# A change to a kernel

A Trainium2 kernel in Tile for eight cores. Each change is traced through the code before it is run; then its result is given, and at the end why.

## The inputs

From the reference program:

~~~python
D_MODEL = 1024
BATCH = 1
SEQ = 1024
DEPTH = 1
MIX_WIDTH = D_MODEL
SGU_GROUPS = 4
SGU_CH = D_MODEL // 8
SGU_WIDTH = SGU_GROUPS * SGU_CH
CHUNK = 128
DIFF_HEADS = 4
DIFF_QK_DIM = D_MODEL // 16
DIFF_V_DIM = 2 * DIFF_QK_DIM
DIFF_QK_WIDTH = DIFF_HEADS * 2 * DIFF_QK_DIM
DIFF_WIDTH = DIFF_HEADS * DIFF_V_DIM
Q_BLOCK = 128
IN_WIDTH = 2 * SGU_WIDTH + 2 * DIFF_QK_WIDTH + DIFF_WIDTH
MEM_LEN = 256
MEM_HEADS = 4
MEM_HEAD_DIM = D_MODEL // MEM_HEADS
MEM_WIDTH = MEM_HEADS * MEM_HEAD_DIM
N_GROUPS = 4
EXPERTS_PER_GROUP = 8
N_EXPERTS = N_GROUPS * EXPERTS_PER_GROUP
TOP_K = 2
D_EXPERT = D_MODEL // 2
EXPERT_BLOCK = 128
RMS_EPS = 1e-6
LN_EPS = 1e-5
kernel_name = "hymba_sgu_diffattn_alibi_memxattn_hmoe"
~~~

The reference program's inputs, by name, type and shape, before any split over the cores:

~~~text
x: bfloat16 [1, 1024, 1024]
mem: bfloat16 [1, 256, 1024]
norm_mix: bfloat16 [1, 1024]
w_in: bfloat16 [1, 1024, 2560]
sgu_ln_g: bfloat16 [1, 4, 128]
sgu_ln_b: bfloat16 [1, 4, 128]
sgu_w: bfloat16 [1, 4, 128, 128]
sgu_b: bfloat16 [1, 4, 128]
lambda_q1: bfloat16 [1, 64]
lambda_k1: bfloat16 [1, 64]
lambda_q2: bfloat16 [1, 64]
lambda_k2: bfloat16 [1, 64]
diff_subln: bfloat16 [1, 128]
w_out: bfloat16 [1, 1024, 1024]
norm_xq: bfloat16 [1, 1024]
norm_mem: bfloat16 [1, 1024]
w_q_mem: bfloat16 [1, 1024, 1024]
w_kv_mem: bfloat16 [1, 1024, 2048]
w_o_mem: bfloat16 [1, 1024, 1024]
norm_ffn: bfloat16 [1, 1024]
w_router_group: bfloat16 [1, 1024, 4]
b_router_group: bfloat16 [1, 4]
w_router_expert: bfloat16 [1, 1024, 32]
b_router_expert: bfloat16 [1, 32]
w_gate: bfloat16 [1, 32, 1024, 512]
w_up: bfloat16 [1, 32, 1024, 512]
w_down: bfloat16 [1, 32, 512, 1024]
norm_final: bfloat16 [1024]
~~~

## The kernel

This version passes the check below. Parts that the changes do not touch are left out, as marked.

~~~python
import numpy as np
import concourse.bass as bass
import concourse.tile as tile
from concourse import mybir
from contextlib import ExitStack
from concourse.replica_groups import get_cc_xor_peer_info
F32 = mybir.dt.float32
BF = mybir.dt.bfloat16
F16 = mybir.dt.float16
I32 = mybir.dt.int32
ACT = mybir.ActivationFunctionType
ALU = mybir.AluOpType
AX = mybir.AxisListType
ENG = mybir.EngineType
G8 = [list(range(8))]
C = 24
C0 = 16
C1 = C - C0
A2A = "R p S f -> S p R f"
# ... lines 20 to 23 left out
    with tc.manual_schedule(engines={ENG.PE, ENG.Activation, ENG.DVE, ENG.Pool, ENG.SP}):
        body(tc, ins, outs)
def body(tc, ins, outs):
    nc = tc.nc
    pid_sp = nc.sync.partition_id()
    pid_pl = nc.gpsimd.partition_id()
    with ExitStack() as es:
        cst = es.enter_context(tc.sbuf_pool(name="cst", bufs=1))
        wts = es.enter_context(tc.sbuf_pool(name="wts", bufs=1))
# ... lines 33 to 35 left out
        pA = esA.enter_context(tc.sbuf_pool(name="pA", bufs=1))
        def k4(shape, dt, name):
            return pA.tile(shape, dt, tag="k4", bufs=4, name=name)
        def ps(shape=(128, 512), dt=F32):
            return psp.tile(list(shape), dt, tag="ps", bufs=8, name="pst")
        def small(shape, dt=F32, name="sm"):
            return act.tile(list(shape), dt, name=name)
        def load(dst, src, after=None, **kw):
            d = nc.sync.dma_start(out=dst, in_=src, **kw)
            if after is not None:
                tc.add_manual_dep(d.ins, after.ins.name,
                                  mybir.DependencyInfo(mybir.DependencyClass.Sync, mybir.DependencyReason.DATA), reason="pace")
            return d
        dummy = cst.tile([128, 1], F32, name="dummy")
        def mark():
            return nc.gpsimd.memset(dummy[:], 0.0)
        def bigw(name):
            return wts.tile([128, 8, 1024], BF, tag="bigw", bufs=4, name=name)
        def w8(name, shape):
            return wts.tile(shape, BF, tag="w8", bufs=3, name=name)
# ... lines 56 to 59 left out
        w_in = ins["w_in"][0].rearrange("(k p) n -> p k n", p=128)
        w_qk = bigw("w_qk")
        gl = cst.tile([29, 128], BF, name="gl")
        sgw = wts.tile([128, 4, 128], BF, name="sgw")
        lng = pA.tile([128, 512], BF, name="lng")
        lnb = pA.tile([128, 512], BF, name="lnb")
# ... lines 66 to 78 left out
        w_uv = bigw("w_uv")
        mem = k4([128, 2, 1024], BF, "mem")
        load(mem[:], ins["mem"][0].rearrange("(m p) d -> p m d", p=128))
        w_kv = wts.tile([128, 8, 256], BF, name="w_kv")
# ... lines 83 to 88 stand in the diff
        tabd = nc.inline_tensor(tab, name="core_table")
        pc = cst.tile([128, 4], F32, name="pc")
        nc.gpsimd.dma_start(out=pc[:], in_=tabd[bass.ds(pid_pl, 1), :].rearrange("a b -> (a b)").partition_broadcast(128))
        idf = cst.tile([128, 128], F32, name="idf")
        nc.gpsimd.memset(idf[:], 1.0)
        nc.gpsimd.affine_select(out=idf[:], in_=idf[:], compare_op=ALU.is_equal, fill=0.0, base=0,
# ... lines 95 to 97 left out
        idb = cst.tile([128, 128], BF, name="idb")
        nc.vector.tensor_copy(idb[:], idf[:])
        idh = cst.tile([128, 128], F16, name="idh")
        nc.vector.tensor_copy(idh[:], idf[:])
        def powm(out, in_, eps):
# ... lines 103 to 109 stand in the diff
            for _ in range(n):
                nc.tensor.matmul(p[:, :w], wz[:, 0:128], wz[:, :w], start=True, stop=True)
        junk = act.tile([128, 1024], BF, name="junk")
        def sq(src, n, ms):
            nc.scalar.activation(junk[:, :src.shape[-1]], src, ACT.Square, scale=float(n) ** -0.5, accum_out=ms)
        def mm(out, pairs, start=True, stop=True, chk=False):
            n = len(pairs)
            for i, (l, r) in enumerate(pairs):
                nc.tensor.matmul(out, l, r, start=(start and i == 0), stop=(stop and i == n - 1), skip_group_check=chk)
        def split(hi, lo, src):
            nc.scalar.copy(hi, src)
            nc.vector.tensor_tensor(out=lo, in0=src, in1=hi, op=ALU.subtract)
# ... lines 122 to 130 stand in the diff
                    k = 4 * q + j
                    gsplit(out[0][:, k], out[1][:, k], pp[j % 2][:, 128 * (j // 2):128 * (j // 2) + 128], g[:, k:k + 1])
        def hilo(name):
# ... lines 134 to 141 stand in the diff
        warm(30)
        pg = ps((128, 1024), BF)
        nc.tensor.transpose(pg[:, 0:8], gmx[:], idb[0:8, 0:8])
        gTm = cst.tile([128, 8], F32, name="gTm")
        nc.vector.tensor_copy(gTm[:], pg[:, 0:8])
        ms = small([128, 1], name="msx")
        sq(x[:], 1024, ms[:])
        powm(ms[:], ms[:], 1e-6)
# ... lines 150 to 155 stand in the diff
        nc.vector.tensor_copy(bias[:], ioi[:])
        nc.vector.tensor_scalar(out=bias[:], in0=bias[:], scalar1=pc[:, 0:1], scalar2=None, op0=ALU.mult)
        nc.gpsimd.affine_select(out=bias[:, 896:1024], in_=bias[:, 896:1024], compare_op=ALU.is_ge, fill=-1e30,
                                base=0, pattern=[[-1, 128]], channel_multiplier=1)
        tri = cst.tile([128, 128], BF, name="tri")
# ... lines 161 to 168 stand in the diff
                for b, (p, off) in enumerate(((pq, 0), (pk, 512))):
                    for h in range(4):
                        nc.tensor.matmul(p[:, 128 * h:128 * h + 128], w_qk[:, k, off + 128 * h:off + 128 * h + 128], hT[t][:, k],
                                         start=(k == 0 and t == 0 and h == 0), stop=(k == 7 and t == 1 and h == 3),
                                         skip_group_check=True)
# ... lines 174 to 177 left out
        g_mem, g_xq, g_ffn = gT[:, 0:8], gT[:, 8:16], gT[:, 16:24]
        sgbT = gT[:, 25:29]
# ... lines 180 to 187 stand in the diff
                nc.scalar.activation(hi, src, ACT.Copy, scale=sc)
                nc.vector.scalar_tensor_tensor(out=lo, in0=src, scalar=sc, in1=hi, op0=ALU.mult, op1=ALU.subtract)
        Q = pA.tile([128, 8, 128], BF, name="Q")
# ... lines 191 to 194 left out
        with tc.collective(replica_groups=G8, shared_outs=[Q[:], K[:], KL[:], V[:], KV[:]], sems=3) as cc:
            s_qk, s_v, s_kv = cc.sems
            qh, ql, kh, kl = qk
# ... lines 198 to 206 stand in the diff
            pv = p[:].rearrange("p (h d) -> p h d", h=4)
            nc.scalar.copy(vd[:, 0::2, 0], pv)
            nc.vector.tensor_tensor(out=vd[:, 0::2, 1], in0=pv, in1=vd[:, 0::2, 0], op=ALU.subtract)
            nc.vector.tensor_copy(vd[:, 1::2], vd[:, 0::2])
            cc.remote_dma_broadcast_einops(V[:].rearrange("p r a d -> p r (a d)"), vd[:].rearrange("p r a d -> p r (a d)"),
# ... lines 212 to 230 stand in the diff
                p = ps()
                mm(p[:], [(hT[i][:, k], w_uv[:, k, 512 - 512 * n:1024 - 512 * n]) for k in range(8) for i in range(2)])
                nc.scalar.activation((gv[:].rearrange("p g c -> p (g c)"), uu[:])[n], p[:], ACT.Gelu)
            osend = [None]
            st = {}
            def S(i):
# ... lines 237 to 240 left out
                for c in range(nch):
# ... lines 242 to 244 left out
                    mm(p[:, :w], [(Q[:, i], K[:, kb]), (Q[0:64, i], KL[:, kb])])
                    nc.vector.tensor_tensor_reduce(out=sb[:, 512 * c:512 * c + w], in0=p[:, :w],
                                                   in1=bias[:, 1024 - nk + 512 * c:1024 - nk + 512 * c + w],
# ... lines 248 to 254 stand in the diff
            def T(i):
                pr, sm = st[i]
                nk = (i + 1) * 128
                pT = ps((128, 1024), F16)
                for b in range(i + 1):
                    nc.tensor.transpose(pT[:, 128 * b:128 * b + 128], pr[:, 128 * b:128 * b + 128], idh[:])
# ... lines 261 to 268 stand in the diff
                if i == 7:
                    osend[0] = pA.tile([128, 8, 128], F32, tag="mo", bufs=2, name="osend")
                po = ps((128, 128))
                mm(po[:], [(pts[:, 128 * b:128 * b + 128], V[:, b, a]) for b in range(i + 1) for a in range(2)])
                nc.scalar.activation(osend[0][:, i], po[:], ACT.Copy, scale=co[:])
            def mem_norm(dgs):
                for q in range(2):
                    pp = ps(), ps()
# ... lines 277 to 301 left out
            def sgu_w():
                pw = ps((128, 1024), BF)
                for g in range(4):
                    nc.tensor.transpose(pw[:, 128 * g:128 * g + 128], sgw[:, g], idb[:])
                nc.scalar.copy(wsT[:].rearrange("p g t -> p (g t)"), pw[:, :512])
                nc.gpsimd.affine_select(out=wsT[:], in_=wsT[:], compare_op=ALU.is_ge, fill=0.0, base=0,
                                        pattern=[[0, 4], [1, 128]], channel_multiplier=-1)
            mv = small([128, 4, 2], name="mv")
            lr = small([128, 4], name="lr")
            def sgu_stats():
                st6 = small([128, 4, 6], name="st6")
                for g in range(4):
                    nc.vector.bn_stats(out=st6[:, g], in_=gv[:, g])
                    nc.vector.bn_aggr(out=mv[:, g], in_=st6[:, g])
                nc.gpsimd.tensor_copy(lr[:], mv[:, :, 1])
                powm(lr[:], lr[:], 1e-5)
            def sgu_ln():
                for g in range(4):
                    nc.vector.tensor_scalar(out=gv[:, g], in0=gv[:, g], scalar1=mv[:, g, 0:1], scalar2=lr[:, g:g + 1],
                                            op0=ALU.subtract, op1=ALU.mult)
                nc.gpsimd.tensor_tensor(out=vnf, in0=vnf, in1=lng[:], op=ALU.mult)
                nc.gpsimd.tensor_tensor(out=vnf, in0=vnf, in1=lnb[:], op=ALU.add)
            def sgu_mm():
# ... lines 325 to 329 left out
                for g in range(4):
                    sl = slice(128 * g, 128 * g + 128)
                    nc.vector.scalar_tensor_tensor(out=ao[:, sl], in0=p[:, sl], scalar=sgbT[:, g:g + 1], in1=uu[:, sl],
                                                   op0=ALU.add, op1=ALU.mult)
            cT = hilo("cT")
            def a_T():
                p = ps()
# ... lines 337 to 350 stand in the diff
            ld = small([128, 2], name="ld")
            nc.vector.tensor_reduce(out=ld[:], in_=lp[:], axis=AX.X, op=ALU.add)
            le = small([128, 2], name="le")
            nc.scalar.activation(le[:], ld[:], ACT.Exp)
            lam = small([128, 1], name="lam")
            nc.vector.tensor_tensor(out=lam[:], in0=le[:, 0:1], in1=le[:, 1:2], op=ALU.subtract)
            nc.vector.tensor_scalar(out=lam[:], in0=lam[:], scalar1=0.2, scalar2=pc[:, 2:3], op0=ALU.add, op1=ALU.mult)
# ... lines 358 to 380 stand in the diff
        T(2)
        S(0)
        P(2)
        T(1)
# ... lines 385 to 411 stand in the diff
        WE = {}
        def load_expert(e, after=None):
            wgu = bigw("wgu")
            wd = w8("wd", [128, 4, 1024])
            for t, d in ((wgu[:, :, 0:512], wg_d), (wgu[:, :, 512:1024], wu_d), (wd[:], wd_d)):
                load(t, d[bass.ds(pid_sp * 4 + e, 1)].rearrange("o p k f -> p (o k) f"), after=after)
            WE[e] = (wgu, wd)
        load_expert(0)
        px = ps(), ps()
# ... lines 421 to 438 stand in the diff
            for n in range(2):
# ... lines 440 to 447 stand in the diff
            return o, r
        xT = hilo("xT")
# ... lines 450 to 453 left out
        qT = hilo("qT")
        oT = (pA.tile([128, 8, 128], BF, tag="qk", bufs=4, name="oTh"), pA.tile([128, 8, 128], BF, tag="qk", bufs=4, name="oTl"))
# ... lines 456 to 468 stand in the diff
            for R in (2 * hd, 2 * hd + 1):
                prs += [(qT[0][:, R], KV[:, R, 0]), (qT[0][:, R], KV[:, R, 1]), (qT[1][:, R], KV[:, R, 0])]
# ... lines 471 to 484 left out
        def mD(hd):
            p = ps((128, 256))
            for j in range(2):
                R = 2 * hd + j
                mm(p[:, 128 * j:128 * j + 128],
                   [(KV[:, R, 2 + a, 128 * m:128 * m + 128], mpT[:, 2 * hd + m]) for m in range(2) for a in range(2)])
            sl = slice(2 * hd, 2 * hd + 2)
            split(oT[0][:, sl], oT[1][:, sl], p[:].rearrange("p (j t) -> p j t", j=2))
        def mE(hd):
            for n in range(2):
                sl = slice(512 * n, 512 * n + 512)
# ... lines 496 to 508 stand in the diff
        mB(3)
        mC(2)
# ... lines 511 to 517 left out
        mE(2)
        tT = hilo("tT")
# ... lines 520 to 532 stand in the diff
        nc.vector.tensor_scalar(out=gmask[:, :, 0], in0=lg[:, 0:4], scalar1=gm[:], scalar2=-1e30, op0=ALU.is_lt, op1=ALU.mult)
        el = small([128, 4, 8], name="el")
        nc.vector.tensor_tensor(out=el[:], in0=lg[:, 4:36].rearrange("p (g e) -> p g e", g=4),
                                in1=gmask[:].broadcast_to([128, 4, 8]), op=ALU.add)
        elf = el[:].rearrange("p g e -> p (g e)")
        m8 = small([128, 8], name="m8")
# ... lines 539 to 579 stand in the diff
        gsum = small([128, 1], name="gsum")
        nc.scalar.activation(gex[:], lg[:, 0:4], ACT.Exp, bias=gneg[:], accum_out=gsum[:])
        dl = small([128, 1], name="dl")
# ... lines 583 to 595 left out
        W = small([128, 32], name="W")
        nc.vector.tensor_scalar(out=W[:], in0=oh1[:], scalar1=w1[:], scalar2=None, op0=ALU.mult)
        nc.vector.scalar_tensor_tensor(out=W[:], in0=oh2[:], scalar=w2[:], in1=W[:], op0=ALU.mult, op1=ALU.add)
        Wv = W[:].rearrange("p (r e) -> p e r", e=4)
# ... lines 600 to 659 stand in the diff
                mm(pc_[n][:], [(cm0[:, e], y0r[:, e, sl])], start=(e == 0), stop=False)
            for n in range(2):
# ... lines 662 to 707 stand in the diff
~~~

## The check

Each version is built for the chip and then run in the instruction-level simulator with its race detector on. The run must end, and the outputs must be finite and agree with the reference within bounds. A version can fail by a data race, a semaphore race, a deadlock, NaN or inf, wrong values, a read of memory that it has not written, or a refusal by the build. The simulator fills memory that was never written with NaN and refuses most reads of bytes that still belong to an earlier tile. Tile gives a tile its slot at its first write; tiles of one tag take their slots in the order in which the code first writes them, while other ready work may be reordered; a deadlock over slots is found when the kernel is built. The race detector takes semaphore waits and drains, with what follows from them, as order. Queue order serves between TensorE's matmuls and transposes, except in the row-tile case below; on another engine it does not order a compute instruction's write after an earlier compute instruction's read, whatever the distance. It also counts as data races, when nothing orders them, two engines on one PSUM bank and 32-partition quadrant, reads included; two matmuls from different row tiles of one tiling mode into one bank and quadrant; and two Pool instructions in which different Q7 cores both read or both write the same 16 partitions, the cores being counted from each operand's start partition. A wait on an engine's compute instruction covers its earlier compute instructions. Most reads of SBUF or PSUM bytes last written under another tensor's name are refused, padding included.

## Change 1, to the kernel above

~~~diff
--- before.py
+++ after.py
@@ -83,6 +83,11 @@
         wkv_d = ins["w_kv_mem"][0].rearrange("(k p) n -> p k n", p=128)
         load(w_kv[:, :, 0:128], wkv_d[:, :, bass.ds(pid_sp * 128, 128)])
         load(w_kv[:, :, 128:256], wkv_d[:, :, bass.ds(pid_sp * 128 + 1024, 128)])
+        load(sgw[:], ins["sgu_w"][0].rearrange("g t s -> t g s"))
+        load(lng[:], ins["sgu_ln_g"][0].rearrange("g c -> (g c)").partition_broadcast(128))
+        load(lnb[:], ins["sgu_ln_b"][0].rearrange("g c -> (g c)").partition_broadcast(128))
+        load(w_uv[:, 0:4], w_in[:, 0:4, 0:1024])
+        load(w_uv[:, 4:8], w_in[:, 4:8, 0:1024])
         tab = np.zeros((8, 4), np.float32)
         for c in range(8):
             tab[c] = [2.0 ** (-2.0 * (c // 2 + 1)), 1.0 - c % 2, float(c % 2), 0.0]
@@ -103,7 +108,7 @@
             n = out.free_size() if callable(out.free_size) else out.free_size
             nc.gpsimd.tensor_scalar(out=out, in0=in_, scalar1=eps, scalar2=None, op0=ALU.add)
             nc.gpsimd.tensor_tensor(out=out, in0=out, in1=mhalf[:, 0:n], op=ALU.pow)
-        wz = cst.tile([128, 512], BF, name="wz")
+        wz = cst.tile([128, 128], BF, name="wz")
         nc.gpsimd.memset(wz[:], 0.0)
         def warm(n, w=128):
             p = ps()
@@ -122,9 +127,11 @@
         def gsplit(hi, lo, src, g):
             nc.scalar.activation(hi, src, ACT.Copy, scale=g)
             nc.vector.scalar_tensor_tensor(out=lo, in0=src, scalar=g, in1=hi, op0=ALU.mult, op1=ALU.subtract)
-        def banked(out, make, g):
+        def banked(out, make, g, mid=None):
             for q in range(2):
                 pp = ps(), ps()
+                if q and mid:
+                    mid()
                 for j in range(4):
                     make(4 * q + j, pp[j % 2][:, 128 * (j // 2):128 * (j // 2) + 128])
                 for j in range(4):
@@ -134,8 +141,8 @@
             return (act.tile([128, 8, 128], BF, tag="hlh", bufs=2, name=name + "h"),
                     act.tile([128, 8, 128], BF, tag="hll", bufs=2, name=name + "l"))
         def diag(r, name):
-            dh = pA.tile([128, 128], BF, tag="dh", bufs=2, name=name + "h")
-            dl = pA.tile([128, 128], BF, tag="dl", bufs=2, name=name + "l")
+            dh = pA.tile([128, 128], BF, tag="dh", bufs=3, name=name + "h")
+            dl = pA.tile([128, 128], BF, tag="dl", bufs=3, name=name + "l")
             nc.vector.tensor_scalar(out=dh[:], in0=idf[:], scalar1=r, scalar2=None, op0=ALU.mult)
             nc.vector.scalar_tensor_tensor(out=dl[:], in0=idf[:], scalar=r, in1=dh[:], op0=ALU.mult, op1=ALU.subtract)
             return dh[:], dl[:]
@@ -150,6 +157,9 @@
         dg = diag(ms[:], "dgx")
         hT = hilo("hT")
         banked(hT, lambda k, p: mm(p, [(x[:, 128 * k:128 * k + 128], d) for d in dg]), gTm)
+        mm_ = small([128, 2], name="msm")
+        for m in range(2):
+            sq(mem[:, m], 1024, mm_[:, m:m + 1])
         ioi = k4([128, 1024], I32, "ioi")
         nc.gpsimd.iota(ioi[:], pattern=[[1, 1024]], base=-896, channel_multiplier=-1)
         bias = pA.tile([128, 1024], F32, name="bias")
@@ -161,8 +171,12 @@
         nc.gpsimd.memset(tri[:], 1.0)
         nc.gpsimd.affine_select(out=tri[:], in_=tri[:], compare_op=ALU.is_gt, fill=0.0, base=0,
                                 pattern=[[1, 128]], channel_multiplier=-1)
+        onesb = cst.tile([128, 128], BF, name="onesb")
+        nc.gpsimd.memset(onesb[:], 1.0)
         ioc_i = cst.tile([128, C], I32, name="ioc_i")
         nc.gpsimd.iota(ioc_i[:], pattern=[[1, C]], base=0, channel_multiplier=0)
+        powm(mm_[:], mm_[:], 1e-6)
+        dgm = [diag(mm_[:, m:m + 1], "dgm%d" % m) for m in range(2)]
         pq, pk = ps(), ps()
         for k in range(8):
             for t in range(2):
@@ -180,8 +194,8 @@
         gsub = cst.tile([128, 1], F32, name="gsub")
         nc.vector.tensor_scalar(out=gsub[:], in0=gT[:, 24:25], scalar1=0.8, scalar2=None, op0=ALU.mult)
         qk = [pA.tile([64, 8, 128], BF, tag="qk", bufs=4, name="qk%d" % i) for i in range(4)]
-        for b, p in ((0, pq), (2, pk)):
-            for s in range(2):
+        for s in range(2):
+            for b, p in ((0, pq), (2, pk)):
                 src = p[64 * s:64 * s + 64].rearrange("p (h t) -> p h t", h=4)
                 hi, lo = qk[b][:, s::2], qk[b + 1][:, s::2]
                 sc = 0.125 if b == 0 else 1.0
@@ -198,9 +212,6 @@
             for o, i in ((Q[0:64], qh), (K[0:64], kh), (K[64:128], kh), (Q[64:128], ql), (KL[:], kl)):
                 cc.remote_dma_broadcast_einops(o, i[:], remote_sem=s_qk, rearrange=A2A)
             cc.wait_inc(s_qk, 80, acquire=[Q[:], K[:], KL[:]])
-            m_qk = mark()
-            load(w_uv[:, 0:4], w_in[:, 0:4, 0:1024], after=m_qk)
-            load(w_uv[:, 4:8], w_in[:, 4:8, 0:1024])
             vd = pA.tile([128, 8, 2, 128], BF, tag="vo", name="vd")
             p = ps()
             mm(p[:], [(hT[i][:, k], w_v[:, k]) for k in range(8) for i in range(2)])
@@ -212,19 +223,12 @@
                                            remote_sem=s_v, rearrange=A2A)
             cc.wait_inc(s_v, 16, acquire=[V[:]])
             m_v = mark()
-            load(sgw[:], ins["sgu_w"][0].rearrange("g t s -> t g s"), after=m_v)
-            load(lng[:], ins["sgu_ln_g"][0].rearrange("g c -> (g c)").partition_broadcast(128))
-            load(lnb[:], ins["sgu_ln_b"][0].rearrange("g c -> (g c)").partition_broadcast(128))
             w_out = bigw("w_out")
             wo_d = ins["w_out"][0].rearrange("(k p) n -> p k n", p=128)
-            load(w_out[:, 0:4], wo_d[:, 0:4])
+            load(w_out[:, 0:4], wo_d[:, 0:4], after=m_v)
             load(w_out[:, 4:8], wo_d[:, 4:8])
-            mm_ = small([128, 2], name="msm")
             mnh = pA.tile([128, 8, 256], BF, tag="mo", bufs=2, name="mnh")
             mnl = pA.tile([128, 8, 256], BF, tag="mo", bufs=2, name="mnl")
-            for m in range(2):
-                sq(mem[:, m], 1024, mm_[:, m:m + 1])
-            powm(mm_[:], mm_[:], 1e-6)
             gv = pA.tile([128, 4, 128], F32, name="gv")
             uu = pA.tile([128, 512], F32, name="uu")
             def gate(n):
@@ -248,7 +252,7 @@
                                                    scale=1.0, scalar=-3e38, op0=ALU.add, op1=ALU.max, accum_out=mxs[:, c:c + 1])
                 nmx = small([128, 1], name="nmx%d" % i)
                 nc.vector.tensor_reduce(out=nmx[:], in_=mxs[:, :nch], axis=AX.X, op=ALU.max, negate=True)
-                pr = pA.tile([128, 1024], F16, tag="pr", bufs=3, name="pr")
+                pr = pA.tile([128, 1024], F16, tag="pr", bufs=2, name="pr")
                 sm = small([128, 1], name="smx%d" % i)
                 nc.scalar.activation(pr[:, :nk], sb[:, :nk], ACT.Exp, bias=nmx[:], accum_out=sm[:])
                 st[i] = [pr, sm]
@@ -261,8 +265,7 @@
                 pts = pA.tile([128, 1024], F16, tag="pts", bufs=2, name="pts")
                 nc.vector.tensor_copy(pts[:, :nk], pT[:, :nk])
                 co = small([128, 1], name="co%d" % i)
-                nc.vector.reciprocal(co[:], sm[:])
-                nc.vector.tensor_tensor(out=co[:], in0=co[:], in1=sgn[:], op=ALU.mult)
+                nc.vector.tensor_tensor(out=co[:], in0=sgn[:], in1=sm[:], op=ALU.divide)
                 st[i] = [pts, co]
             def P(i):
                 pts, co = st[i]
@@ -337,14 +340,17 @@
                 for j in range(4):
                     nc.tensor.transpose(p[:, 128 * j:128 * j + 128], ao[:, 128 * j:128 * j + 128], idf[:])
                 split(cT[0][:, 0:4], cT[1][:, 0:4], p[:].rearrange("p (j t) -> p j t", j=4))
-            mem_norm([diag(mm_[:, m:m + 1], "dgm%d" % m) for m in range(2)])
+            mem_norm(dgm)
+            gate(0)
+            sgu_w()
             mem_k()
+            sgu_stats()
             mem_v()
             cc.remote_dma_broadcast_einops(KV[:].rearrange("p r a d -> p r (a d)"), kvs[:].rearrange("p a d -> p (a d)"),
                                            remote_sem=s_kv, repeat="R p f -> S p R f")
             cc.wait_inc(s_kv, 16, acquire=[KV[:]])
             m_kv = mark()
-            gate(0)
+            sgu_ln()
             gate(1)
             lp = small([128, 2, 64], name="lp")
             nc.vector.tensor_tensor(out=lp[:], in0=lamv[:, 0::2], in1=lamv[:, 1::2], op=ALU.mult)
@@ -358,23 +364,21 @@
             sgn = small([128, 1], name="sgn")
             nc.vector.tensor_tensor(out=sgn[:], in0=pc[:, 1:2], in1=lam[:], op=ALU.subtract)
             S(7)
+            sgu_mm()
             S(6)
-        sgu_w()
-        sgu_stats()
+        a_T()
         T(7)
         S(5)
         P(7)
         T(6)
         S(4)
         P(6)
-        sgu_ln()
         T(5)
         S(3)
         P(5)
         T(4)
         S(2)
         P(4)
-        sgu_mm()
         T(3)
         S(1)
         P(3)
@@ -385,27 +389,28 @@
         T(0)
         P(1)
         P(0)
-        a_T()
         w_q = bigw("w_q")
         wq_d = ins["w_q_mem"][0].rearrange("(k p) n -> p k n", p=128)
         load(w_q[:, 0:4], wq_d[:, 0:4], after=m_kv)
         load(w_q[:, 4:8], wq_d[:, 4:8])
+        w_o = bigw("w_o")
+        wom_d = ins["w_o_mem"][0].rearrange("(k p) n -> p k n", p=128)
+        load(w_o[:, 0:4], wom_d[:, 0:4])
+        load(w_o[:, 4:8], wom_d[:, 4:8])
         orecv = pA.tile([128, 8, 128], F32, tag="vo", name="orecv")
         with tc.collective(replica_groups=G8, shared_outs=[orecv[:]], sems=1) as cc:
             (recv,) = cc.sems
             cc.remote_dma_broadcast_einops(orecv[:], osend[0][:], remote_sem=recv, rearrange=A2A)
             cc.wait_inc(recv, 16, acquire=[orecv[:]])
             m_o = mark()
-        w_o = bigw("w_o")
-        wom_d = ins["w_o_mem"][0].rearrange("(k p) n -> p k n", p=128)
-        load(w_o[:, 0:4], wom_d[:, 0:4], after=m_o)
-        load(w_o[:, 4:8], wom_d[:, 4:8])
         brt = cst.tile([128, 36], BF, name="brt")
-        load(brt[:, 0:4], ins["b_router_group"][0].partition_broadcast(128))
+        load(brt[:, 0:4], ins["b_router_group"][0].partition_broadcast(128), after=m_o)
         load(brt[:, 4:36], ins["b_router_expert"][0].partition_broadcast(128))
         w_r = wts.tile([128, 8, 36], BF, name="w_r")
         load(w_r[:, :, 0:4], ins["w_router_group"][0].rearrange("(k p) n -> p k n", p=128))
         load(w_r[:, :, 4:36], ins["w_router_expert"][0].rearrange("(k p) n -> p k n", p=128))
+        gffr = cst.tile([128, 1024], BF, name="gffr")
+        load(gffr[:], ins["norm_ffn"][0].partition_broadcast(128))
         wg_d = ins["w_gate"][0].rearrange("e (k p) f -> e p k f", p=128)
         wu_d = ins["w_up"][0].rearrange("e (k p) f -> e p k f", p=128)
         wd_d = ins["w_down"][0].rearrange("e (k p) f -> e p k f", p=128)
@@ -421,18 +426,25 @@
         for n in range(2):
             sl = slice(512 * n, 512 * n + 512)
             mm(px[n][:], [(cT[i][:, k], w_out[:, k, sl]) for k in range(4) for i in range(2)], stop=False)
+        warm(32)
         oo = k4([128, 4, 128], F32, "oo")
-        nc.vector.tensor_tensor(out=oo[:], in0=orecv[:, 0::2], in1=orecv[:, 1::2], op=ALU.add)
         oms = small([128, 4], name="oms")
+        for h in range(2):
+            nc.vector.tensor_tensor(out=oo[:, 2 * h:2 * h + 2], in0=orecv[:, 4 * h:4 * h + 4:2], in1=orecv[:, 4 * h + 1:4 * h + 4:2], op=ALU.add)
         for g in range(4):
             sq(oo[:, g], 128, oms[:, g:g + 1])
         powm(oms[:], oms[:], 1e-6)
         for g in range(4):
-            nc.vector.tensor_scalar(out=oo[:, g], in0=oo[:, g], scalar1=oms[:, g:g + 1], scalar2=None, op0=ALU.mult)
-        p = ps()
+            if g % 2:
+                nc.scalar.activation(oo[:, g], oo[:, g], ACT.Copy, scale=oms[:, g:g + 1])
+            else:
+                nc.vector.tensor_scalar(out=oo[:, g], in0=oo[:, g], scalar1=oms[:, g:g + 1], scalar2=None, op0=ALU.mult)
+        pp = ps(), ps()
         for g in range(4):
-            nc.tensor.transpose(p[:, 128 * g:128 * g + 128], oo[:, g], idf[:])
-        gsplit(cT[0][:, 4:8], cT[1][:, 4:8], p[:].rearrange("p (j t) -> p j t", j=4), gsub[:])
+            nc.tensor.transpose(pp[g // 2][:, 128 * (g % 2):128 * (g % 2) + 128], oo[:, g], idf[:])
+        for h in range(2):
+            sl = slice(4 + 2 * h, 6 + 2 * h)
+            gsplit(cT[0][:, sl], cT[1][:, sl], pp[h][:, 0:256].rearrange("p (j t) -> p j t", j=2), gsub[:])
         def residual(px, lhs, w, ks, res, name, gcols, tT):
             o = act.tile([128, 1024], F32, tag="big", bufs=2, name=name)
             ms2 = small([128, 2], name="ms_" + name)
@@ -440,8 +452,10 @@
                 sl = slice(512 * n, 512 * n + 512)
                 mm(px[n][:], [(lhs[i][:, k], w[:, k, sl]) for k in ks for i in range(2)], start=False)
                 nc.vector.tensor_tensor(out=o[:, sl], in0=px[n][:], in1=res[:, sl], op=ALU.add)
-                sq(o[:, sl], 1024, ms2[:, n:n + 1])
-            banked(tT, lambda k, p: nc.tensor.transpose(p, o[:, 128 * k:128 * k + 128], idf[:]), gcols)
+                if n == 0:
+                    sq(o[:, sl], 1024, ms2[:, 0:1])
+            banked(tT, lambda k, p: nc.tensor.transpose(p, o[:, 128 * k:128 * k + 128], idf[:]), gcols,
+                   mid=lambda: sq(o[:, 512:1024], 1024, ms2[:, 1:2]))
             r = small([128, 1], name="r_" + name)
             nc.vector.tensor_tensor(out=r[:], in0=ms2[:, 0:1], in1=ms2[:, 1:2], op=ALU.add)
             powm(r[:], r[:], 1e-6)
@@ -456,13 +470,18 @@
         mp = pA.tile([128, 4, 256], F16, tag="qk", bufs=4, name="mp")
         mpT = pA.tile([128, 8, 128], F16, tag="qk", bufs=4, name="mpT")
         px2 = []
-        def mA(hd):
-            p = ps((128, 256))
-            for j in range(2):
-                jj = 2 * hd + j
-                mm(p[:, 128 * j:128 * j + 128], [(w_q[:, k, 128 * jj:128 * jj + 128], xT[t][:, k]) for k in range(8) for t in range(2)])
-            sl = slice(2 * hd, 2 * hd + 2)
-            split(qT[0][:, sl], qT[1][:, sl], p[:].rearrange("p (j t) -> p j t", j=2))
+        def mA(hp):
+            p = ps()
+            for k in range(8):
+                for t in range(2):
+                    for j in range(4):
+                        jj = 4 * hp + j
+                        nc.tensor.matmul(p[:, 128 * j:128 * j + 128], w_q[:, k, 128 * jj:128 * jj + 128], xT[t][:, k],
+                                         start=(k == 0 and t == 0 and j == 0), stop=(k == 7 and t == 1 and j == 3),
+                                         skip_group_check=True)
+            for a in range(2):
+                sl = slice(4 * hp + 2 * a, 4 * hp + 2 * a + 2)
+                split(qT[0][:, sl], qT[1][:, sl], p[:, 256 * a:256 * a + 256].rearrange("p (j t) -> p j t", j=2))
         def mB(hd):
             p = ps((128, 256))
             prs = []
@@ -496,13 +515,11 @@
                 mm(px2[n][:], [(oT[i][:, k], w_o[:, k, sl]) for k in (2 * hd, 2 * hd + 1) for i in range(2)],
                    start=(hd == 0), stop=False)
         mA(0)
+        load_expert(2)
         mA(1)
         mB(0)
-        mA(2)
         mB(1)
         mC(0)
-        mA(3)
-        load_expert(2)
         mB(2)
         mC(1)
         mD(0)
@@ -520,13 +537,16 @@
         x2, r2 = residual(px2, oT, w_o, (6, 7), x1, "x2", g_ffn, tT)
         esA.close()
         pC = es.enter_context(tc.sbuf_pool(name="pC", bufs=1, reuse_waits="tile"))
+        x2g = act.tile([128, 1024], F32, tag="big", bufs=2, name="x2g")
         tb = pC.tile([128, 1024], BF, name="tb")
-        gfin = pC.tile([128, 1024], BF, name="gfin")
+        for n in range(2):
+            sl = slice(512 * n, 512 * n + 512)
+            nc.gpsimd.tensor_tensor(out=x2g[:, sl], in0=x2[:, sl], in1=gffr[:, sl], op=ALU.mult)
         p = ps((128, 36))
         mm(p[:], [(tT[i][:, k], w_r[:, k]) for k in range(8) for i in range(2)])
         lg = small([128, 36], name="lg")
         nc.vector.scalar_tensor_tensor(out=lg[:], in0=p[:], scalar=r2[:], in1=brt[:], op0=ALU.mult, op1=ALU.add)
-        nc.scalar.activation(tb[:], x2[:], ACT.Copy, scale=r2[:])
+        nc.scalar.activation(tb[:], x2g[:], ACT.Copy, scale=r2[:])
         gm = small([128, 1], name="gm")
         nc.vector.tensor_reduce(out=gm[:], in_=lg[:, 0:4], axis=AX.X, op=ALU.max)
         gmask = small([128, 4, 1], name="gmask")
@@ -539,41 +559,89 @@
         nc.vector.max(out=m8[:], in_=elf)
         ab = pC.tile([128, 32], BF, name="ab")
         nc.vector.tensor_scalar(out=ab[:], in0=elf, scalar1=m8[:, 1:2], scalar2=None, op0=ALU.is_ge)
-        p = ps((128, 32))
         warm(12)
-        mm(p[:], [(tri[:], ab[:])])
+        prk = ps((128, 64))
+        nc.tensor.matmul(prk[:, 0:32], tri[:], ab[:], start=True, stop=True)
+        nc.tensor.matmul(prk[:, 32:64], onesb[:], ab[:], start=True, stop=True)
         warm(8)
         slot = small([128, 32], name="slot")
-        nc.vector.scalar_tensor_tensor(out=slot[:], in0=p[:], scalar=1.0, in1=ab[:], op0=ALU.add, op1=ALU.mult)
+        nc.vector.scalar_tensor_tensor(out=slot[:], in0=prk[:, 0:32], scalar=1.0, in1=ab[:], op0=ALU.add, op1=ALU.mult)
         ioc = cst.tile([128, C], F32, name="ioc")
         nc.gpsimd.tensor_scalar(out=ioc[:], in0=ioc_i[:], scalar1=1.0, scalar2=None, op0=ALU.add)
-        D = pC.tile([128, 4, 8, C], BF, name="D")
+        D0 = pC.tile([128, 4, 8, C0], BF, name="D0")
+        D1 = pC.tile([128, 4, 8, C1], BF, name="D1")
         slv = slot[:].rearrange("p (s e) -> p e s", e=4)
-        for e in range(4):
-            nc.vector.tensor_tensor(out=D[:, e], in0=slv[:, e].unsqueeze(2).broadcast_to([128, 8, C]),
-                                    in1=ioc[:].unsqueeze(1).broadcast_to([128, 8, C]), op=ALU.is_equal)
-        xs = pC.tile([128, 4, 8, 8, C], BF, name="xs")
-        xr = pC.tile([128, 4, 8, 8, C], BF, name="xr")
-        with tc.collective(replica_groups=G8, shared_outs=[xr[:]], sems=4) as cc:
+        def onehot(D, e, lo, n):
+            nc.vector.tensor_tensor(out=D[:, e], in0=slv[:, e].unsqueeze(2).broadcast_to([128, 8, n]),
+                                    in1=ioc[:, lo:lo + n].unsqueeze(1).broadcast_to([128, 8, n]), op=ALU.is_equal)
+        gfin = pC.tile([128, 1024], BF, name="gfin")
+        xs0 = pC.tile([128, 4, 8, 8, C0], BF, name="xs0")
+        xr0 = pC.tile([128, 4, 8, 8, C0], BF, name="xr0")
+        xs1 = pC.tile([128, 8, 4, 8, C1], BF, name="xs1")
+        xr1 = pC.tile([128, 8, 4, 8, C1], BF, name="xr1")
+        cnt = small([128, 32], name="cnt")
+        cntr = small([1, 8, 4], name="cntr")
+        ys1 = pC.tile([8 * C1, 4, 1024], BF, name="ys1")
+        with tc.collective(replica_groups=G8, shared_outs=[xr0[:], xr1[:], cntr[:]], sems=6) as cc:
             for e in range(4):
-                for dp in range(4):
-                    pp = ps((128, 2 * 8 * C))
-                    for j in range(2):
-                        dt = 2 * dp + j
-                        mm(pp[:, 192 * j:192 * j + 192], [(tb[:, 128 * dt:128 * dt + 128], D[:, e].rearrange("p s c -> p (s c)"))])
-                    for j in range(2):
-                        dt = 2 * dp + j
-                        src = pp[:, 192 * j:192 * j + 192].rearrange("p (s c) -> p s c", s=8)
-                        if dp % 2:
-                            nc.scalar.activation(xs[:, e, :, dt], src, ACT.Copy, scale=g_ffn[:, dt:dt + 1])
-                        else:
-                            nc.vector.tensor_scalar(out=xs[:, e, :, dt], in0=src, scalar1=g_ffn[:, dt:dt + 1], scalar2=None, op0=ALU.mult)
-                cc.remote_dma_broadcast_einops(xr[:, e].rearrange("p r k c -> p r (k c)"), xs[:, e].rearrange("p r k c -> p r (k c)"),
+                onehot(D0, e, 0, C0)
+                for q in range(2):
+                    p = ps()
+                    for j in range(4):
+                        dt = 4 * q + j
+                        nc.tensor.matmul(p[:, 128 * j:128 * j + 128], tb[:, 128 * dt:128 * dt + 128],
+                                         D0[:, e].rearrange("p s c -> p (s c)"), start=True, stop=True)
+                    src = p[:].rearrange("p (k s c) -> p s k c", k=4, s=8)
+                    if q:
+                        nc.scalar.copy(xs0[:, e, :, 4 * q:4 * q + 4], src)
+                    else:
+                        nc.vector.tensor_copy(xs0[:, e, :, 4 * q:4 * q + 4], src)
+                if e == 0:
+                    nc.vector.tensor_copy(cnt[:], prk[:, 32:64])
+                cc.remote_dma_broadcast_einops(xr0[:, e].rearrange("p r k c -> p r (k c)"), xs0[:, e].rearrange("p r k c -> p r (k c)"),
                                                remote_sem=cc.sems[e], rearrange=A2A)
-                cc.wait_inc(cc.sems[e], 16, acquire=[xr[:, e]])
+                cc.wait_inc(cc.sems[e], 16, acquire=[xr0[:, e]])
+            cc.remote_dma_broadcast_einops(cntr[:], cnt[0:1].rearrange("p (s e) -> p s e", s=8), remote_sem=cc.sems[4], rearrange=A2A)
+            cc.wait_inc(cc.sems[4], 16, acquire=[cntr[:]])
+            HC, YS = {}, {}
+            def GU(e):
+                wgu, wd = WE[e]
+                hc = pC.tile([128, 4, 8 * C0], BF, tag="hc", bufs=2, name="hc")
+                pgt, put = ps(), ps()
+                for p, o in ((pgt, 0), (put, 512)):
+                    for m in range(4):
+                        f = o + 128 * m
+                        mm(p[:, 128 * m:128 * m + 128], [(wgu[:, k, f:f + 128], xr0[:, e, :, k]) for k in range(8)])
+                sg = pC.tile([128, 512], F32, tag="sg", bufs=2, name="sg")
+                nc.scalar.activation(sg[:], pgt[:], ACT.Silu)
+                nc.vector.tensor_tensor(out=hc[:].rearrange("p m c -> p (m c)"), in0=put[:], in1=sg[:], op=ALU.mult)
+                HC[e] = hc
+            GU(0)
+            for e in range(4):
+                onehot(D1, e, C0, C1)
+            for dt in range(8):
+                p = ps((128, 32 * C1))
+                nc.tensor.matmul(p[:], tb[:, 128 * dt:128 * dt + 128], D1[:].rearrange("p e s c -> p (e s c)"), start=True, stop=True)
+                src = p[:].rearrange("p (e s c) -> p s e c", e=4, s=8)
+                if dt % 2:
+                    nc.scalar.copy(xs1[:, :, :, dt], src)
+                else:
+                    nc.vector.tensor_copy(xs1[:, :, :, dt], src)
+            cc.remote_dma_broadcast_einops(xr1[:].rearrange("p r e k c -> p r (e k c)"), xs1[:].rearrange("p r e k c -> p r (e k c)"),
+                                           remote_sem=cc.sems[5], rearrange=A2A)
+            cc.wait_inc(cc.sems[5], 16, acquire=[xr1[:]])
             m_x = mark()
         load(gfin[:], ins["norm_final"][:].partition_broadcast(128), after=m_x)
         load_expert(3)
+        nc.gpsimd.memset(ys1[:], 0.0)
+        flg = small([1, 8], I32, name="flg")
+        flf = small([1, 8], name="flf")
+        nc.vector.tensor_reduce(out=flf[:, 0:4], in_=cntr[:].rearrange("p r e -> p e r"), axis=AX.X, op=ALU.max)
+        nc.vector.tensor_reduce(out=flf[:, 4:5], in_=cnt[0:1], axis=AX.X, op=ALU.max)
+        nc.vector.tensor_copy(flg[:, 0:5], flf[:, 0:5])
+        TIER = (ENG.PE, ENG.Activation, ENG.DVE)
+        filled = [nc.values_load(flg[:, e:e + 1], engines=TIER, min_val=0, max_val=128) for e in range(4)]
+        most = nc.values_load(flg[:, 4:5], min_val=0, max_val=128)
         gneg = small([128, 1], name="gneg")
         nc.vector.tensor_scalar(out=gneg[:], in0=gm[:], scalar1=-1.0, scalar2=None, op0=ALU.mult)
         gex = small([128, 4], name="gex")
@@ -600,60 +668,84 @@
         dwc = pC.tile([128, 4, 8, C0], BF, name="dwc")
         dwd = pC.tile([128, 4, 8, C1], BF, name="dwd")
         for e in range(4):
-            nc.gpsimd.tensor_tensor(out=dwc[:, e], in0=D[:, e, :, 0:C0], in1=Wv[:, e].unsqueeze(2).broadcast_to([128, 8, C0]), op=ALU.mult)
-            nc.gpsimd.tensor_tensor(out=dwd[:, e], in0=D[:, e, :, C0:C], in1=Wv[:, e].unsqueeze(2).broadcast_to([128, 8, C1]), op=ALU.mult)
-        cm0 = pC.tile([128, 4, 128], BF, name="cm0")
-        cm1 = pC.tile([64, 4, 128], BF, name="cm1")
+            nc.gpsimd.tensor_tensor(out=dwc[:, e], in0=D0[:, e], in1=Wv[:, e].unsqueeze(2).broadcast_to([128, 8, C0]), op=ALU.mult)
+            nc.gpsimd.tensor_tensor(out=dwd[:, e], in0=D1[:, e], in1=Wv[:, e].unsqueeze(2).broadcast_to([128, 8, C1]), op=ALU.mult)
+        cm0 = pC.tile([8 * C0, 4, 128], BF, name="cm0")
+        cm1 = pC.tile([8 * C1, 4, 128], BF, name="cm1")
         def combine_mats():
-            p0 = ps((128, 1024), BF)
-            for e in range(4):
-                nc.tensor.transpose(p0[:, 128 * e:128 * e + 128], dwc[:, e].rearrange("p r c -> p (r c)"), idb[:])
-            nc.vector.tensor_copy(cm0[:].rearrange("p e t -> p (e t)"), p0[:, :512])
-            p1 = ps((128, 1024), BF)
-            for e in range(4):
-                nc.tensor.transpose(p1[0:64, 128 * e:128 * e + 128], dwd[:, e].rearrange("p r c -> p (r c)"), idb[:])
-            nc.vector.tensor_copy(cm1[:].rearrange("p e t -> p (e t)"), p1[0:64, :512])
-        y0r = pC.tile([128, 4, 1024], BF, name="y0r")
-        y1r = pC.tile([64, 4, 1024], BF, name="y1r")
-        HC = {}
+            for cm, dw, n in ((cm0, dwc, 8 * C0), (cm1, dwd, 8 * C1)):
+                p0 = ps((128, 1024), BF)
+                for e in range(4):
+                    nc.tensor.transpose(p0[0:n, 128 * e:128 * e + 128], dw[:, e].rearrange("p r c -> p (r c)"), idb[:])
+                nc.vector.tensor_copy(cm[:].rearrange("p e t -> p (e t)"), p0[0:n, :512])
+        y0r = pC.tile([8 * C0, 4, 1024], BF, name="y0r")
+        y1r = pC.tile([8 * C1, 4, 1024], BF, name="y1r")
         pc_ = []
-        def GU(e):
-            wgu, wd = WE[e]
-            hc = pC.tile([128, 4, 8 * C], BF, tag="hc", bufs=2, name="hc")
-            for m2 in range(2):
-                pgt, put = ps((128, 2 * 8 * C)), ps((128, 2 * 8 * C))
-                for p, o in ((pgt, 0), (put, 512)):
-                    for j in range(2):
-                        f = o + 128 * (2 * m2 + j)
-                        mm(p[:, 192 * j:192 * j + 192], [(wgu[:, k, f:f + 128], xr[:, e, :, k]) for k in range(8)])
-                sg = pC.tile([128, 2 * 8 * C], F32, tag="sg", bufs=2, name="sg")
-                nc.scalar.activation(sg[:], pgt[:], ACT.Silu)
-                sgv = sg[:].rearrange("p (m r c) -> p m r c", m=2, r=8)
-                puv = put[:].rearrange("p (m r c) -> p m r c", m=2, r=8)
-                for j in range(2):
-                    m = 2 * m2 + j
-                    for (a, b, lo, n) in ((0, C0, 0, 128), (C0, C, 128, 64)):
-                        nc.vector.tensor_tensor(out=hc[:, m, lo:lo + n].rearrange("p (r c) -> p r c", r=8),
-                                                in0=puv[:, j, :, a:b], in1=sgv[:, j, :, a:b], op=ALU.mult)
-            HC[e] = hc
         def DN(e, cc):
             wgu, wd = WE[e]
-            hc = HC[e]
             ys0 = pC.tile([128, 1024], BF, tag="ys0", bufs=2, name="ys0")
-            ys1 = pC.tile([64, 1024], BF, tag="ys1", bufs=2, name="ys1")
             for n in range(2):
                 sl = slice(512 * n, 512 * n + 512)
                 p = ps()
-                mm(p[:], [(hc[:, m, 0:128], wd[:, m, sl]) for m in range(4)])
-                nc.scalar.copy(ys0[:, sl], p[:])
+                mm(p[:], [(HC[e][:, m], wd[:, m, sl]) for m in range(4)])
+                if n:
+                    nc.vector.tensor_copy(ys0[:, sl], p[:])
+                else:
+                    nc.scalar.copy(ys0[:, sl], p[:])
             cc.remote_dma_broadcast_einops(y0r[:, e], ys0[:], remote_sem=cc.sems[e], rearrange="R (S c) f -> S (R c) f")
-            for n in range(2):
-                sl = slice(512 * n, 512 * n + 512)
-                p = ps()
-                mm(p[0:64], [(hc[:, m, 128:192], wd[:, m, sl]) for m in range(4)])
-                nc.vector.tensor_copy(ys1[:, sl], p[0:64])
-            cc.remote_dma_broadcast_einops(y1r[:, e], ys1[:], remote_sem=cc.sems[e], rearrange="R (S c) f -> S (R c) f")
+        def TIER1(e, cc):
+            wgu, wd = WE[e]
+            n1 = 8 * C1
+            with tc.If(filled[e] > C0):
+                hc = pC.tile([128, 4, n1], BF, tag="hc1", name="hc1")
+                pgt, put = ps(), ps()
+                for p, o in ((pgt, 0), (put, 512)):
+                    for m in range(4):
+                        f = o + 128 * m
+                        mm(p[:, n1 * m:n1 * m + n1], [(wgu[:, k, f:f + 128], xr1[:, :, e, k]) for k in range(8)])
+                sg = pC.tile([128, 4 * n1], F32, tag="sg1", name="sg1")
+                nc.scalar.activation(sg[:], pgt[:, 0:4 * n1], ACT.Silu)
+                nc.vector.tensor_tensor(out=hc[:].rearrange("p m c -> p (m c)"), in0=put[:, 0:4 * n1], in1=sg[:], op=ALU.mult)
+                for n in range(2):
+                    sl = slice(512 * n, 512 * n + 512)
+                    p = ps()
+                    mm(p[0:n1], [(hc[:, m], wd[:, m, sl]) for m in range(4)])
+                    if n:
+                        nc.vector.tensor_copy(ys1[:, e, sl], p[0:n1])
+                    else:
+                        nc.scalar.copy(ys1[:, e, sl], p[0:n1])
+            cc.remote_dma_broadcast_einops(y1r[:, e], ys1[:, e], remote_sem=cc.sems[e], rearrange="R (S c) f -> S (R c) f")
             cc.wait_inc(cc.sems[e], 32, acquire=[y0r[:, e], y1r[:, e]])
+        def SPILL():
+            wgu, wd = WE[0]
+            with tc.If(most > C):
+                tbT = pC.tile([128, 8, 128], BF, tag="tbT", name="tbT")
+                p = ps((128, 1024), BF)
+                for k in range(8):
+                    nc.tensor.transpose(p[:, 128 * k:128 * k + 128], tb[:, 128 * k:128 * k + 128], idb[:])
+                nc.vector.tensor_copy(tbT[:].rearrange("p k t -> p (k t)"), p[:])
+                wov = small([128, 32], name="wov")
+                nc.vector.tensor_scalar(out=wov[:], in0=slot[:], scalar1=float(C), scalar2=None, op0=ALU.is_gt)
+                nc.vector.tensor_tensor(out=wov[:], in0=wov[:], in1=W[:], op=ALU.mult)
+                with tc.For_i(0, 32) as ex:
+                    for t, d in ((wgu[:, :, 0:512], wg_d), (wgu[:, :, 512:1024], wu_d), (wd[:], wd_d)):
+                        nc.sync.dma_start(out=t, in_=d[bass.ds(ex, 1)].rearrange("o p k f -> p (o k) f"))
+                    wcol = pC.tile([128, 1], F32, tag="wcol", name="wcol")
+                    nc.vector.tensor_copy(wcol[:], wov[:, bass.ds(ex, 1)])
+                    hc = pC.tile([128, 4, 128], BF, tag="hcs", name="hcs")
+                    pgt, put = ps(), ps()
+                    for p, o in ((pgt, 0), (put, 512)):
+                        for m in range(4):
+                            f = o + 128 * m
+                            mm(p[:, 128 * m:128 * m + 128], [(wgu[:, k, f:f + 128], tbT[:, k]) for k in range(8)])
+                    sg = pC.tile([128, 512], F32, tag="sgs", name="sgs")
+                    nc.scalar.activation(sg[:], pgt[:], ACT.Silu)
+                    nc.vector.tensor_tensor(out=hc[:].rearrange("p m c -> p (m c)"), in0=put[:], in1=sg[:], op=ALU.mult)
+                    for n in range(2):
+                        sl = slice(512 * n, 512 * n + 512)
+                        p = ps()
+                        mm(p[:], [(hc[:, m], wd[:, m, sl]) for m in range(4)])
+                        nc.vector.scalar_tensor_tensor(out=x2[:, sl], in0=p[:], scalar=wcol[:], in1=x2[:, sl], op0=ALU.mult, op1=ALU.add)
         def CB(e):
             for n in range(2):
                 sl = slice(512 * n, 512 * n + 512)
@@ -662,46 +754,51 @@
                 sl = slice(512 * n, 512 * n + 512)
                 mm(pc_[n][:], [(cm1[:, e], y1r[:, e, sl])], start=False, stop=(e == 3))
         with tc.collective(replica_groups=G8, shared_outs=[y0r[:], y1r[:]], sems=4) as cc:
-            GU(0)
             GU(1)
             DN(0, cc)
+            TIER1(0, cc)
+            SPILL()
+            GU(2)
             combine_mats()
-            GU(2)
             DN(1, cc)
+            TIER1(1, cc)
             fa = bigw("fa")
             nc.gpsimd.memset(fa[:, 1:8], 0.0)
             GU(3)
             DN(2, cc)
+            TIER1(2, cc)
             pc_ += [ps(), ps()]
             CB(0)
-            CB(1)
             DN(3, cc)
+            TIER1(3, cc)
+        CB(1)
         CB(2)
-        CB(3)
         x3 = act.tile([128, 1024], F32, tag="big", bufs=2, name="x3")
         ms3 = small([128, 2], name="ms3")
-        for n in range(2):
-            sl = slice(512 * n, 512 * n + 512)
-            nc.vector.tensor_tensor(out=x3[:, sl], in0=pc_[n][:], in1=x2[:, sl], op=ALU.add)
-            sq(x3[:, sl], 1024, ms3[:, n:n + 1])
         r3 = small([128, 1], name="r3")
-        nc.vector.tensor_tensor(out=r3[:], in0=ms3[:, 0:1], in1=ms3[:, 1:2], op=ALU.add)
-        powm(r3[:], r3[:], 1e-6)
         fo = pC.tile([128, 1024], BF, name="fo")
-        nc.vector.scalar_tensor_tensor(out=fo[:], in0=x3[:], scalar=r3[:], in1=gfin[:], op0=ALU.mult, op1=ALU.mult)
-        with tc.collective(replica_groups=G8, shared_outs=[fa[:]], sems=1) as cc:
-            (recv,) = cc.sems
+        o = outs[0][0].rearrange("(r p) f -> p r f", p=128)
+        with tc.collective(replica_groups=G8, shared_outs=[fa[:]], sems=2) as cc:
+            CB(3)
+            for n in range(2):
+                sl = slice(512 * n, 512 * n + 512)
+                nc.vector.tensor_tensor(out=x3[:, sl], in0=pc_[n][:], in1=x2[:, sl], op=ALU.add)
+                sq(x3[:, sl], 1024, ms3[:, n:n + 1])
+            nc.vector.tensor_tensor(out=r3[:], in0=ms3[:, 0:1], in1=ms3[:, 1:2], op=ALU.add)
+            powm(r3[:], r3[:], 1e-6)
+            nc.vector.scalar_tensor_tensor(out=fo[:], in0=x3[:], scalar=r3[:], in1=gfin[:], op0=ALU.mult, op1=ALU.mult)
             for arm in tc.SwitchCoreId([ENG.Pool], n=256):
                 rank = arm.logical % 8
                 if rank:
                     to = get_cc_xor_peer_info(arm.logical, rank, node_id_4=arm.node_id_4)
-                    cc.remote_dma(fa[:, rank], fo[:], remote_sem=recv, pid=to.peer_pid, routing_id=to.peer_routing_id,
+                    cc.remote_dma(fa[:, rank], fo[:], remote_sem=cc.sems[rank // 4], pid=to.peer_pid, routing_id=to.peer_routing_id,
                                   dma_engine_mask=to.peer_dma_mask)
                 else:
-                    total = sum(bin(get_cc_xor_peer_info(arm.logical + r, r, node_id_4=arm.node_id_4).peer_dma_mask).count("1")
-                                for r in range(1, 8))
                     cc.wait_entry_barrier(synchronizes=[fo[:]])
-                    cc.wait_inc(recv, total, acquire=[fa[:]])
-        o = outs[0][0].rearrange("(r p) f -> p r f", p=128)
+                    for h, rr in ((0, range(1, 4)), (1, range(4, 8))):
+                        total = sum(bin(get_cc_xor_peer_info(arm.logical + r, r, node_id_4=arm.node_id_4).peer_dma_mask).count("1")
+                                    for r in rr)
+                        cc.wait_inc(cc.sems[h], total, acquire=[fa[:, rr[0]:rr[-1] + 1]])
         nc.sync.dma_start(out=o[:, 0], in_=fo[:])
-        nc.sync.dma_start(out=o[:, 1:8], in_=fa[:, 1:8])
+        nc.sync.dma_start(out=o[:, 1:4], in_=fa[:, 1:4])
+        nc.sync.dma_start(out=o[:, 4:8], in_=fa[:, 4:8])
~~~

### Trace

1. Hunks in order.
 - 83: sgw, lng, lnb, w_uv loads move to the start.
 - 103: `wz` becomes [128,128].
 - 122: `banked` gains `mid`. 134: tags dh/dl get bufs=3.
 - 150–198: mem squares and `dgm` move up, `onesb` is new; the qk split order is swapped; pacing moves.
 - 212–248: `w_out` load paced by `m_v`; tag pr bufs 3→2. 261: divide.
 - 337–385: the sgu pieces are interleaved with mem and S/T/P; `w_o` is loaded earlier; `gffr` is new.
 - 421–456: `oo` in halves, `mid` square, `mA` does four column blocks in one bank.
 - 496: `load_expert(2)` earlier.
 - 520–539: `x2g` in tag "big" (bufs 2), counts by `onesb`.
 - 541–600: D0/D1, xs0/xr0, xs1/xr1, cnt/cntr, six semaphores, `values_load`.
 - 600–662: TIER1 under `tc.If`, SPILL under `tc.If` with a `tc.For_i` that reuses `WE[0]`.
 - 662–707: a two-semaphore final gather.

2. `wz`. `warm` reads `wz[:, 0:128]` and `wz[:, :w]` with w=128 by default. The printed calls are `warm(30)`, `warm(32)`, `warm(12)`, `warm(8)`, none with a larger w. A call in left-out lines cannot be judged. Closed for printed lines.

3. `mid` in `banked`. For q=1 two PSUM tiles are named, then `sq(o[:, 512:1024], ...)` writes ms2[:, 1:2]. `r` adds ms2[:, 0:1] and ms2[:, 1:2] after `banked` returns. Both columns are written by then.

4. tag dh/dl, bufs=3. dgx is followed by dgm0 and dgm1, three tiles in all, and `dgm` is read by `mem_norm(dgm)` later. Three slots hold all three; nothing waits.

5. tag pr, bufs=2. Order is S(7), S(6), T(7), S(5), T(6), S(4), and so on. S(5)'s pr needs the slot of pr7, whose last reader is T(7), issued before S(5). S(4) needs pr6, read by T(6), also issued before. The trip S(0) comes after T(2) and T(3); it needs pr2, read by T(2). Closed by the printed order.

6. `mA`. Four blocks of 128 fp32 columns fill one bank; `start` is set only at k=0, t=0, j=0. That clears the bits of the bank, so blocks j=1..3 overwrite on their first write and accumulate afterwards. The Trainium skill's PSUM page gives exactly this idiom: first flag only on the first matmul issued in the bank, disjoint columns. Trips: 8·2·4 = 64 matmuls, the last with stop. `mB(0)` reads qT columns 0–1 after mA(0) and mA(1). Correct values.

7. tag "big", bufs=2: x1, x2, x2g, x3. x2g is written after x1's last read (`residual` for x2). x3's first write reads x2, so it must not wait on x2's slot; x2g's last reader is `nc.scalar.activation(tb[:], x2g[:], ...)`, long before, so a slot is free. With slots taken from a free pool, x3 gets x2g's. Closes on that rule.

8. Count path. `onesb.T @ ab` gives per-expert totals on every partition; prk [128,64] fp32 lies in one bank, with start on both halves: the second clears bits only, not data of the first, which is finished. `cnt[0:1]` goes by all-to-all to cntr [1,8,4]; reduce gives flf 0–3, column 4 is the local maximum. D0 covers slots 1–16, D1 17–24; shapes 8·16=128 and 8·8=64 match cm0 and cm1. `ys1` is zeroed, so a skipped tier sends zeros. Finite.

9. New operands. The dwc/dwd multiplications on Pool touch SBUF only; `cnt` from PSUM is a DVE copy. `xr1[:, :, e, k]` is [128, 8, 8], 64 moving columns. The D1 matmul has 256 columns, within a bank. Legal.

10. tag bigw, bufs=4: w_qk, w_uv, w_out, w_q, w_o, wgu0, wgu1, wgu2, wgu3, fa. wgu3 is the ninth and can take the slot of w_o, whose last read is in the x2 residual, before `load_expert(3)`. fa needs a slot, that of wgu0, whose last accessor is SPILL, issued before the `fa` memset. Closed.

11. tag w8, bufs=3: `return wts.tile(shape, BF, tag="w8", bufs=3, name=name)`. Each `load_expert` takes one, `wd = w8("wd", [128, 4, 1024])`. Four experts are loaded into three slots. The call for expert 1 is in left-out lines; the last left-out range (583–595) precedes every GU(1), DN and SPILL, so all four loads are written before SPILL whichever place it has. Hence the fourth wd, wd3 by the printed order 0, 2, 3 with 1 unseen, needs an earlier wd released. Is that release reachable?

12. Old release: the last reader of wd0 was `DN(0, cc)` on PE. PE could get there while SP stood at the wd3 load, because nothing PE needed sat behind that load on SP. So the old wait was harmless.

13. New release: the last accessors of wd0 are in SPILL. It does `wgu, wd = WE[0]`, and in its loop `nc.sync.dma_start(out=t, ...)` over `(wd[:], wd_d)`, then PE reads `wd[:, m, sl]`. A tile's release depends on all its accessors, so wd0 is free only after SPILL, whether or not `most > C` at run time.

14. Where does SP stand? `load_expert(3)` is written just after the token collective, before `most = nc.values_load(flg[:, 4:5], ...)` and before SPILL. All three loads go through `nc.sync`, and `tc.manual_schedule(engines={..., ENG.SP})` covers SP, so SP follows the written order. SP must issue the wd3 load, which needs wd0's slot, before SPILL's branch and its weight DMAs on SP. Those must finish before wd0 is released. The cycle: wd3 load → release of wd0 → SPILL → SP past the wd3 load.

15. Can another slot break it? wd1 and wd2 are read by DN(1)/TIER1(1) and DN(2)/TIER1(2), written after SPILL on PE. SPILL's `tc.If(most > C)` has DMAs on SP and matmuls on PE, and PE must go past it first. If expert 1 were loaded last, the same holds with wd1 waiting. Could reordering lift the load past SPILL? The order on SP is fixed by the manual schedule, and the `tc.If` is scheduled as one unit, so the load is not slipped inside it. Not broken.

16. TIER1(0) alone would not do this: its body uses PE, Activation and DVE (`TIER`), with no SP instruction. The SP DMAs of SPILL into `WE[0]` close the loop.

17. Final gather. Ranks 1–3 use sems[0], 4–7 sems[1]; the totals are summed over the same ranges; the two stores read fa[:, 1:4] and fa[:, 4:8], matching the acquires. No fault there.

18. Forecast: the slot cycle on tag w8 does not depend on data or timing and is met while the build gives out slots, before anything runs. Most uncertain are the unseen loading of expert 1 and step 7, neither of which removes it. The change is expected to fail as a deadlock.

Verdict before the run: it deadlocks (chance of passing: 7 in 100).

### Result

The version deadlocked.

~~~text
concourse.bass_interp.DeadlockException: Deadlock detected!
Tile wd_1699 (needed by I-1702, InstDMACopy from kernel.py::44) is waiting for a slot of tag 'w8' of pool 'wts' (bufs=3); all of that tag's slots are held by wd_1105, wd_1187, wd_969.
If the tiles on a line above must be live at the same time, raise bufs= for their tag or give some of them another tag.
Core 0, ins I-1762, InstTensorLoad from kernel.py::644 deadlocked waiting for instruction I-1702, InstDMACopy from kernel.py::44 to start in instruction I-1762
Core 0, ins I-1765, InstRegisterAlu from kernel.py::644 deadlocked waiting for instruction I-1762, InstTensorLoad from kernel.py::644 to start in instruction I-1765
Core 0, ins I-1767, InstRegisterAlu from kernel.py::644 deadlocked waiting for instruction I-1762, InstTensorLoad from kernel.py::644 to start in instruction I-1767
Core 0, ins I-1978, BassTileConditionalBlock from kernel.py::721 deadlocked waiting for instruction I-1702, InstDMACopy from kernel.py::44 to start in instruction I-1978
Core 0, ins I-1978, BassTileConditionalBlock from kernel.py::721 
~~~

## Trying a fix

Steps 11 to 14 found this: wd_1699 is the fourth `wd` tile, in tag `w8` (bufs=3). Its load I-1702 holds back the load of `most` at line 644 and SPILL's `tc.If` at 721. The expert 3 load has to follow SPILL; a fourth buffer would need unproven SBUF space.

~~~diff
--- before.py
+++ after.py
@@ -633,5 +633,4 @@
             m_x = mark()
         load(gfin[:], ins["norm_final"][:].partition_broadcast(128), after=m_x)
-        load_expert(3)
         nc.gpsimd.memset(ys1[:], 0.0)
         flg = small([1, 8], I32, name="flg")
@@ -759,4 +758,5 @@
             TIER1(0, cc)
             SPILL()
+            load_expert(3)
             GU(2)
             combine_mats()
~~~

SP now passes the load of `most` and SPILL before it needs the slot of wd0, whose accessors all precede the new place; GU(3) and DN(3) still follow the load. In tag `bigw`, the slots of `w_o` and wgu0 serve wgu3 and `fa`. No space is added. The remaining risk is a fault hidden by the deadlock, above all in the conditional blocks and the loop inside an open collective. Chance of passing: 72 in 100.

The patched version stopped with an error in the simulator.

~~~text
concourse.bass_interp.WorkerFailure: Worker process crashed during simulation: 1 (exit code 1), 2 (exit code 1), 3 (exit code 1), 4 (exit code 1), 5 (exit code 1), 6 (exit code 1), 7 (exit code 1), 8 (exit code 1)
Worker 1 raised NotImplementedError: DVE TensorTensor out=[dt.float32@co7_720_set:[[1, 128], [1, 1]]] in=[dt.float32@sgn_655_set:[[1, 128], [1, 1]], dt.float32@smx7_670_set:[[1, 128], [1, 1]]] op=AluOpType.divide  update:S[DVE_88]++1 layer=timed_kernel: divide has no VectorE implementation on trn2 (neuron-cc rejects it); use GpSimd
(The other workers' errors are in this exception's `raised`, and on stderr.)
~~~

### A second try, on top of the first

The run shows that the deadlock is gone and that another fault, which it hid, now shows. Worker 1 names a DVE TensorTensor with output `co7`, inputs `sgn` and `smx7`, all one column on 128 partitions, and `divide`: trn2 has no VectorE implementation of it. That is the line of `T(i)` that change 1 put in place of a reciprocal and a multiply; `T(7)` reaches it first, and the other seven tiles would meet it too. The texts of the other workers are not printed. No other printed line divides. A repair has to compute `sgn / sm` with supported operations. The message offers GpSimd, but the two VectorE operations come from the passing kernel and keep the small work beside `pts`, so only this line is undone.

~~~diff
--- before.py
+++ after.py
@@ -266,5 +266,6 @@
                 nc.vector.tensor_copy(pts[:, :nk], pT[:, :nk])
                 co = small([128, 1], name="co%d" % i)
-                nc.vector.tensor_tensor(out=co[:], in0=sgn[:], in1=sm[:], op=ALU.divide)
+                nc.vector.reciprocal(co[:], sm[:])
+                nc.vector.tensor_tensor(out=co[:], in0=co[:], in1=sgn[:], op=ALU.mult)
                 st[i] = [pts, co]
             def P(i):
~~~

The reciprocal and multiply stood in the passing kernel with the same tiles, so `co` is computed for all eight blocks, and Tile orders the second operation after the first. No space or slot is added. The simulation stopped early, so everything after the attention is still untested: the counts, the conditional blocks, the loop in SPILL and the two-semaphore gather may hide a race or a wrong value. Chance of passing: 73 in 100.

The patched version passed the check.

The passing run shows that both faults are gone for the check; the patched version was not run on a chip. The patch cures them. It gives up issuing expert 3's loads ahead of SPILL: the `wgu` copies move too, though only `wd` needs the `w8` slot. The single divide becomes two operations again. A pass does not show that SPILL's body ran, and no hunk was tested alone.

## Why change 1 failed

The first fault is decided by the language's rule that a tile's release depends on all its accessors, those inside a conditional block included. Before the change no block on SP stood between the fourth `wd` load and the readers of expert 0's tile, so that wait could end. Placed after `SPILL()`, the load asks for a slot whose accessors are all written before it, so none of them stands behind it on SP.

The deadlock hid a second fault. `T(i)` was given a VectorE `tensor_tensor` with `op=ALU.divide`, an operation which, by the second message, has no VectorE implementation on trn2. The rule is that an operation has to exist on the engine that issues it, whatever its operands and order. The kernel was protected before by using `nc.vector.reciprocal` and a multiply.

On a chip. The build stops while the instructions are being ordered, so no program exists and nothing reaches a chip.

The trace in hindsight. Steps 13 and 14 hold and decided the first fault. The message adds one link that step 14 names only as written later: the load of `most` itself waits for the fourth `wd` load. Step 11 rested on the left-out call for expert 1, and the three `wd` tiles listed as holders bear out its count. Step 15 is supported by the same list.

The trace missed the second fault. Step 1 notes the divide at line 261, but no later step asks whether VectorE has it, and step 9, which ends in "Legal", does not take it up. The patched version leaves step 7's slot for x3 as it was, and passes. It moves the `wgu` load of expert 3 as well.

To carry over. When a change gives an old tile a later accessor, such as a rarely taken `tc.If` that reuses a weight buffer, recount that tag's slots: where `tc.manual_schedule` fixes the order on the load's engine and no other slot of the tag can come free, any load that needs the tile's slot must be written after the new accessor if both use the same engine's queue, or if the accessor waits for anything that stands behind the load on that queue. Finish the trace after finding one fault, and check that each new operation exists on the engine that issues it.
